# A change to a kernel

A Trainium2 kernel in raw Bass. Each change is traced through the code before it is run; then its result is given, and at the end why.

## The inputs

From the reference program:

~~~python
D_MODEL = 1024
BATCH = 1
SEQ = 256
DEPTH = 1
RET_WIDTH = D_MODEL
RET_HEADS = 8
RET_HEAD_DIM = RET_WIDTH // RET_HEADS
RET_CHUNK = 128
ROPE_BASE = 10000.0
LRU_WIDTH = D_MODEL
LRU_BLOCKS = 8
LRU_BLOCK_DIM = LRU_WIDTH // LRU_BLOCKS
LRU_C = 8.0
CONV_WIDTH = 4
MIX_WIDTH = RET_WIDTH + LRU_WIDTH
IN_SPLITS = (RET_WIDTH, 2 * RET_WIDTH, 3 * RET_WIDTH, 4 * RET_WIDTH, 4 * RET_WIDTH + LRU_WIDTH)
IN_WIDTH = 4 * RET_WIDTH + 2 * LRU_WIDTH
NORM_EPS = 1e-6
D_MIX = D_MODEL
HEAD_DIM = 64
ATTN_WIDTH = D_MIX // 2
CONV_WIDTH_2 = D_MIX // 4
POOL_WIDTH = D_MIX - ATTN_WIDTH - CONV_WIDTH_2
N_ATTN_HEADS = ATTN_WIDTH // HEAD_DIM
POOL_WINDOWS = (2, 4, 8, 16)
N_POOL_GROUPS = len(POOL_WINDOWS)
POOL_GROUP = POOL_WIDTH // N_POOL_GROUPS
CONV_K = 3
MOBA_BLOCK = 256
MOBA_TOP_K = 3
NUM_BUCKETS = 32
MAX_DISTANCE = 1024
D_FF = ((8 * D_MODEL // 3 + 255) // 256) * 256
IN_COLS = 3 * ATTN_WIDTH + 3 * CONV_WIDTH_2 + POOL_WIDTH
DEEPNORM_ALPHA = (2.0 * DEPTH) ** 0.25
def setup_inputs(seed=0):
    out = dict(first_inputs(seed))
    for name, value in second_inputs(seed + 1).items():
        if name != "x":
            out[name + "_2"] = value
    for name, value in third_inputs(seed + 2).items():
        if name != "x":
            out[name + "_3"] = value
    return out
def setup_inputs(seed=0):
    import zlib
    import numpy as np
    out = dict(_drawn_inputs(seed))
    spreads = {}
    factors = {'conv_b': 3.721,
     'gate_a_b': 8.0,
     'gate_x_b': 8.0,
     'mem_norm_3': 8.0,
     'ffn1_norm_3': 5.315,
     'xattn_norm_3': 8.0,
     'ffn2_norm_3': 5.523,
     'rwkv_w1_3': 8.0,
     'rwkv_w2_3': 8.0,
     'rwkv_a0_3': 6.872,
     'rwkv_k_k_3': 8.0,
     'rwkv_k_a_3': 5.341,
     'rwkv_ln_w_3': 6.423,
     'rwkv_ln_b_3': 8.0,
     'gmlp_v_norm_3': 33.467,
     'gmlp_b_s_3': 5.336}
    for name, (base, spread) in spreads.items():
        noise = np.random.default_rng([zlib.crc32(name.encode()), seed]).standard_normal(out[name].shape)
        drawn = base * np.exp(spread * noise) if base else spread * noise
        out[name] = __import__('jax').numpy.asarray(drawn.astype(out[name].dtype))
    for name, factor in factors.items():
        out[name] = (out[name] * factor).astype(out[name].dtype)
    return out
~~~

## The kernel

This version passes the check below. Parts that the changes do not touch are left out, as marked.

~~~python
import math
from contextlib import ExitStack
import numpy as np
import concourse.bass as bass
from concourse import mybir
F32 = mybir.dt.float32
ALU = mybir.AluOpType
ACT = mybir.ActivationFunctionType
AX = mybir.AxisListType
P = 128
T = 256
C = 1024
KB = C // P
# ... lines 14 to 18 left out
EPS = 1e-6
def plan():
# ... lines 21 to 28 stand in the diff
              ("l1_ffn1",) + ffn[1:], ("gm_u", 8, 0), ("gm_v", 8, 0), ("gm_out", 0, 8),
              ("l1_xq", 4, 0), ("l1_xo", 0, 4), ("l1_ffn2",) + ffn[1:]]
# ... lines 31 to 36 left out
PLAN = plan()
N_UNITS = -(-PLAN["end"][0] // UNITS) * UNITS
PARAMS = [("norm_in_g", 8), ("conv_w", 32), ("conv_b", 8), ("gate_a_b", 8), ("gate_x_b", 8),
          ("lru_lambda", 8), ("norm_out_g", 8),
          ("conv_w_2", 6), ("pool_scale_2", 2), ("ln1_g_2", 8), ("ln1_b_2", 8), ("ffn_conv_w_2", 132),
# ... lines 42 to 51 left out
def constants():
# ... lines 53 to 66 left out
    inv = (f(10000.0) ** (-np.arange(0, P, 2, dtype=f) / f(P))).astype(f)
    ang = np.arange(T, dtype=f)[None, :] * inv[:, None]
# ... lines 69 to 126 left out
    def step(self, ins):
        self.n += 1
        ins.then_inc(self.sem, 1)
        self.eng.wait_ge(self.sem, self.n)
# ... lines 131 to 133 left out
        self.S = Sems(nc, ctx)
# ... lines 135 to 140 left out
        self.xn = sb("xn", [P, KB, T])
# ... lines 142 to 148 left out
        self.work = [sb(f"work{i}", [P, KB, T]) for i in range(NWORK)]
# ... lines 150 to 153 left out
        self.pad = sb("pad", [P, KB, T + 4])
# ... lines 155 to 159 left out
    def p(self, name, j=0, n=1):
        return self.par[:, PCOL[name] + j:PCOL[name] + j + n]
    def c(self, name):
        a, b = CCOL[name]
        return self.con[:, a:b]
# ... lines 165 to 170 left out
    def wait_read(self, eng, q, j=None):
        v = q // BANKS + 1
        eng.wait_ge(self.S[f"bank_read{q % BANKS}"], v if j is None else j + v)
# ... lines 174 to 204 left out
def norm_units(c, pe, name, k):
    n0, q0 = PLAN[name]
# ... lines 207 to 209 left out
    pe.wait_ge(c.S["xn_ready"], 8 * NK[k] + 8)
# ... lines 211 to 248 left out
def rms_vector(c, dve, name, out):
    rms_recip(c, dve, NK[name])
    dve.wait_ge(c.S["xg_ready"], 8 * GAINED.index(name) + 8)
    for b in range(KB):
        c.nc.vector.tensor_tensor(out[:, b, :], c.xg[:, b, :], c.rstd[:, 0:T], ALU.mult)\
            .then_inc(c.S["xn_ready"], 1)
def rms_vector_gain(c, dve, k, gain, out, src):
    rms_recip(c, dve, k)
    for b in range(KB):
        c.nc.vector.scalar_tensor_tensor(out=out[:, b, :], in0=src[:, b, :], scalar=c.p(*gain(b)),
                                         in1=c.rstd[:, 0:T], op0=ALU.mult, op1=ALU.mult)\
            .then_inc(c.S["xn_ready"], 1)
def rescaled(c, dve, name, u, out):
    n0, q0 = PLAN[name]
# ... lines 263 to 271 left out
def add_residual(c, dve, name, n, scale, gain=None):
# ... lines 273 to 293 left out
    n0, q0 = PLAN[name]
# ... lines 295 to 323 left out
def swiglu_scalar(c, act, name, f):
    n0, q0 = PLAN[name]
    def body(i, j):
        if i == 0:
            c.wait_read(act, q0)
            src = c.t1[:, 0, :]
        else:
            c.wait_done(act, gu_unit(n0, i), j)
            src = c.bank(q0 + 2 * i)
# ... lines 333 to 340 left out
    n0, q0 = PLAN[name]
# ... lines 342 to 348 left out
        ch.step(c.nc.vector.scalar_tensor_tensor(out=c.t1[:, 0, :], in0=c.th[:, 0, :], scalar=1.0,
                                                 in1=c.t1[:, 0, :], op0=ALU.add, op1=ALU.mult))
# ... lines 351 to 369 left out
NORMS = ["b1_in", "b1_out", "mem", "l0_ffn1", "l0_mix", "l0_x", "l0_ffn2",
# ... lines 371 to 377 left out
def b1_scalar(c, act):
    S, nc, W = c.S, c.nc, c.work
# ... lines 380 to 383 left out
    n0, q0 = PLAN["b1_xlru"]
# ... lines 385 to 390 left out
    nc.scalar.activation(c.small[:, 8:16], c.small[:, 0:8], ACT.Exp, scale=-1.0).then_inc(S["b1_exp"], 1)
# ... lines 392 to 405 left out
    n0, q0 = PLAN["b1_q"]
# ... lines 407 to 413 left out
    n0, q0 = PLAN["b1_v"]
# ... lines 415 to 446 left out
def b1_tensor(c, pe):
    S, nc, W = c.S, c.nc, c.work
# ... lines 449 to 451 left out
        n0, q0 = PLAN["b1_xlru"]
        p_unit(c, pe, n0 + u, q0 + u, c.xn)
    n0, q0 = PLAN["b1_q"]
# ... lines 455 to 477 left out
    n0, q1 = PLAN["b1_v"]
# ... lines 479 to 525 left out
    n0, _ = PLAN["b1_out"]
    pe.wait_ge(S["b1_cen"], 4)
    pe.wait_ge(S["b1_var_read"], 4)
    for u in range(8):
        pe.wait_ge(S["b1_y"] if u < 4 else S["b1_y_lru"], u % 4 + 1)
        src = W[0] if u < 4 else W[7]
        d_unit(c, pe, n0 + u, lambda k: src[:, 2 * (u % 4) + k, :], u == 0, u == 7)
def b1_vector(c, dve, ch):
    S, nc, W = c.S, c.nc, c.work
# ... lines 535 to 537 left out
    v.memset(c.pad[:, :, 0:4], 0.0).then_inc(S["b1_pad"], 1)
# ... lines 539 to 560 left out
    ch.step(v.scalar_tensor_tensor(out=s[:, 40:48], in0=s[:, 40:48], scalar=2.0, in1=s[:, 16:24],
                                   op0=ALU.mult, op1=ALU.add))
# ... lines 563 to 568 left out
    def conv(b):
        _, q0 = PLAN["b1_xlru"]
# ... lines 571 to 573 left out
        for tap in range(1, 4):
# ... lines 575 to 580 left out
    def rotate(u):
        _, q0 = PLAN["b1_q"]
        dst = W[u // 4][:, 2 * (u % 4):2 * (u % 4) + 2, :].rearrange("p a b -> p (a b)")
# ... lines 584 to 589 left out
        v.tensor_tensor(dst, dst, c.t1[:, u % 2, :], ALU.add).then_inc(S["b1_rotated"], 1)
    def decay(n):
# ... lines 592 to 594 left out
        v.scalar_tensor_tensor(out=W[5][:, n, :], in0=tmp[:, 1, :], scalar=1.0, in1=W[5][:, n, :],
                               op0=ALU.add, op1=ALU.mult).then_inc(S["b1_ix"], 1)
        dve.wait_ge(S["b1_gate_ready"], 4 * n + 4)
        ch.step(v.scalar_tensor_tensor(out=W[6][:, n, :], in0=e1, scalar=1.0, in1=th,
                                       op0=ALU.add, op1=ALU.mult))
        ch.step(v.tensor_scalar(W[6][:, n, :], W[6][:, n, :], 1.0, None, ALU.add))
        v.scalar_tensor_tensor(out=W[7][:, n, :], in0=e2, scalar=1.0, in1=tf,
                               op0=ALU.add, op1=ALU.mult).then_inc(S["b1_gate_used"], 1)
# ... lines 603 to 617 left out
    def gate(u):
        dst = W[3 + u // 4][:, 2 * (u % 4):2 * (u % 4) + 2, :].rearrange("p a b -> p (a b)")
# ... lines 620 to 628 left out
        ch.step(v.scalar_tensor_tensor(out=W[0][sl], in0=W[0][sl], scalar=0.5, in1=W[9][sl],
                                       op0=ALU.mult, op1=ALU.mult))
# ... lines 631 to 645 left out
    for p in range(5):
# ... lines 647 to 658 left out
        if p < 4:
            dve.wait_ge(S["b1_mean"], p + 1)
            v.tensor_tensor(W[0][:, 2 * p:2 * p + 2, :].rearrange("p a b -> p (a b)"), c.t1[:, 0, :],
                            c.ps[:, 7, :], ALU.subtract).then_inc(S["b1_cen"], 1)
# ... lines 663 to 675 left out
    S, mm = c.S, c.nc.tensor.matmul
# ... lines 677 to 679 left out
        ins = mm(c.ps[:, 4, 0:T], c.c("mean_c"), c.h[:, b, :], start=b == 0, stop=b == KB - 1)
# ... lines 681 to 684 left out
        ins = mm(c.ps[:, 5, 0:T], c.c("mean_c"), c.sq[:, b, :], start=b == 0, stop=b == KB - 1)
# ... lines 686 to 688 left out
def ln_scalar(c, act, k):
    S = c.S
# ... lines 691 to 695 left out
    n0, q0 = PLAN[("mem_k", "mem_v")[k]]
    for u in range(4):
        c.wait_done(act, n0 + u)
        dst = c.work[8][:, 2 * u:2 * u + 2, :] if k == 0 else \
            token_view(c.work[9])[:, :, u * 256:u * 256 + 256]
        c.read(c.nc.scalar.activation(dst, c.bank(q0 + u).rearrange("p (m t) -> p m t", m=2), ACT.Copy), q0 + u)
def ln_vector(c, dve, k, n, gain, bias, ch):
    S, v = c.S, c.nc.vector
    for b in range(4):
        wait_bank(c, dve, ("b2_out", "b2_ffn")[k], n, b)
        v.scalar_tensor_tensor(
            out=c.h[:, 2 * b:2 * b + 2, :], in0=c.h[:, 2 * b:2 * b + 2, :], scalar=ALPHA,
            in1=c.ps[:, 4 + b, :].rearrange("p (m t) -> p m t", m=2), op0=ALU.mult, op1=ALU.add)\
# ... lines 709 to 711 left out
    for b in range(KB):
        v.tensor_tensor(c.h[:, b, :], c.h[:, b, :], c.ps[:, 4, 0:T], ALU.subtract)\
# ... lines 714 to 716 left out
    for b in range(KB):
        dve.wait_ge(S["ln_sq"], k + 1)
        ch.step(v.scalar_tensor_tensor(out=c.h[:, b, :], in0=c.h[:, b, :], scalar=c.p(gain, b),
                                       in1=c.rstd[:, 0:T], op0=ALU.mult, op1=ALU.mult))
        v.tensor_scalar(c.h[:, b, :], c.h[:, b, :], c.p(bias, b), None, ALU.add).then_inc(S["ln_out"], 1)
def b2_views(c):
    W = c.work
    class V:
# ... lines 725 to 727 left out
        cb, cc, cx, pin = (W[2][:, i:i + 2, :] for i in (0, 2, 4, 6))
        mix = W[3]
        logit = [W[6][:, 2 * i:2 * i + 2, :].rearrange("p a b -> p (a b)")[:, 0:384] for i in range(4)]
        pt = [W[8][:, 2 * i:2 * i + 2, :].rearrange("p a b -> p (a b)")[:, 0:384] for i in range(2)]
        sums = [W[5][:, 2 * i:2 * i + 2, :] for i in range(4)]
        pooled = W[1][:, 4:6, :]
# ... lines 734 to 740 stand in the diff
    pe.wait_ge(S["relb_loaded"], 16)
    pe.wait_ge(S["rstd_ready"], NK["b1_out"] + 1)
    mm(c.ps[0:8, 5, 0:384], c.relb[0:32, :], c.c("bucket_hot")[0:32, :], start=True, stop=True)\
        .then_inc(S["b2_bias_mm"], 1)
    for name in ("b2_k", "b2_v"):
        n0, q0 = PLAN[name]
        for u in range(2):
            p_unit(c, pe, n0 + u, q0 + u, c.h, token_major=name == "b2_v")
        if name == "b2_k":
            rms_tensor(c, pe, NK["mem"])
    pe.wait_ge(S["std_ready"], NK["mem"] + 1)
    _, qq = PLAN["b2_q"]
    pe.wait_ge(S["b2_bias_read"], 1)
    for s in range(11):
        if s < 8:
# ... lines 756 to 759 left out
            if s >= 2:
                pe.wait_ge(S["b2_logit"], s - 1)
# ... lines 762 to 769 stand in the diff
            pr = V.logit[hd % 4]
            pe.wait_ge(S["b2_prob"], hd + 1)
# ... lines 772 to 792 left out
    pe.wait_ge(S["b2_pooled"], 1)
    for b in range(2):
        ins = mm(c.ps[:, 5, b * T:b * T + T], c.wpool[:, b, :], V.pooled[:, b, :], start=True, stop=True)
    ins.then_inc(S["b2_pool_mm"], 1)
    n0, _ = PLAN["b2_out"]
    pe.wait_ge(S["b2_o_read"], 4)
    pe.wait_ge(S["b2_conv"], 1)
    pe.wait_ge(S["b2_pool"], 1)
    for u in range(4):
        d_unit(c, pe, n0 + u, lambda k: V.mix[:, 2 * u + k, :], u == 0, u == 3)
# ... lines 803 to 806 left out
def mem_unit(c, pe, u):
    n0, q0 = PLAN["mem_k" if u < 4 else "mem_v"]
    if u == 0:
        pe.wait_ge(c.S["xn_ready"], 8 * NK["mem"] + 8)
    p_unit(c, pe, n0 + u % 4, q0 + u % 4, c.work[7], token_major=u >= 4)
def b2_scalar(c, act):
    S, nc, V = c.S, c.nc, b2_views(c)
    act.wait_ge(S["mem_loaded"], 16)
    for b in range(4):
        squares(c, NK["mem"], b, c.work[7])
    n0, q0 = PLAN["b2_q"]
    for u in range(2, 6):
# ... lines 819 to 821 left out
        if u < 4:
            dst = (V.q if u < 2 else V.k)[:, 2 * (u % 2):2 * (u % 2) + 2, :]
            src = c.bank(q0 + u).rearrange("p (m t) -> p m t", m=2)
        else:
            dst = V.v[:, :, (u - 4) * 256:(u - 4) * 256 + 256]
            src = c.bank(q0 + u).rearrange("p (m n) -> p m n", m=2)
        c.read(nc.scalar.activation(dst, src, ACT.Copy), q0 + u)
    for s in range(11):
        if s < 8:
            act.wait_ge(S["b2_max"], s + 1)
            lg = V.logit[s % 4]
            nc.scalar.activation(lg[:, 0:P], lg[:, 0:P], ACT.Exp, bias=c.small[:, 2 * s:2 * s + 1],
# ... lines 834 to 842 stand in the diff
            hd = s - 2
# ... lines 844 to 847 left out
        if s >= 4 and s % 2 == 0:
            b = s // 2 - 2
            act.wait_ge(S["b2_o"], 2 * b + 2)
            nc.scalar.activation(V.mix[:, b, :], c.ps[:, 7, 256 * (b % 2):256 * (b % 2) + 256], ACT.Copy)\
                .then_inc(S["b2_o_read"], 1)
    ln_scalar(c, act, 0)
    n0, q0 = PLAN["b2_ffn"]
    def body(i, j):
        for g in range(2):
# ... lines 857 to 860 left out
            for m in range(2):
# ... lines 862 to 864 left out
                nc.scalar.activation(V.cv[2 * g + i % 2][:, m, :],
                                     c.bank(q)[:, m * T:m * T + T], ACT.Identity,
                                     scale=col("ffn_conv_w_2", 88 + blk), bias=col("ffn_conv_b_2", blk))\
                    .then_inc(S["b2_tap0"], 1)
        c.wait_read(act, q0 + 2 * i, j)
        nc.scalar.activation(c.th[:, i % 2, :], V.cv[i % 2].rearrange("p m t -> p (m t)"),
                             ACT.Tanh, scale=0.5).then_inc(S["b2_tanh"], 1)
    ffn_loop(act, body)
    ln_scalar(c, act, 1)
def b2_vector(c, dve, ch):
    S, nc, V = c.S, c.nc, b2_views(c)
    v = nc.vector
    for u in range(2):
        rescaled(c, dve, "b2_q", u, V.q[:, 2 * u:2 * u + 2, :])
    dve.wait_ge(S["b2_bias_mm"], 1)
    v.tensor_tensor(c.relg[0:8, :], c.ps[0:8, 5, 0:384], c.c("future")[0:8, :], ALU.add)\
        .then_inc(S["b2_bias_read"], 1)
    c.wait_read(dve, PLAN["b2_q"][1] + 1)
    rms_vector_gain(c, dve, NK["mem"], lambda b: ("mem_norm_3", b), c.work[7], c.work[7])
# ... lines 884 to 890 stand in the diff
            if s >= 4:
                dve.wait_ge(S["b2_turned"], s - 3)
            v.scalar_tensor_tensor(out=lg, in0=c.ps[:, 4 + s % 2, 0:384], scalar=0.125, in1=bias[:, s, :],
                                   op0=ALU.mult, op1=ALU.add).then_inc(S["b2_logit"], 1)
# ... lines 895 to 900 left out
        if s >= 1:
# ... lines 902 to 905 left out
            ch.step(v.tensor_scalar(lg[:, 0:P], lg[:, 0:P], m[:, 66:67], None, ALU.mult))
# ... lines 907 to 933 stand in the diff
                              ALU.mult)
        ch.step(ins) if b == 0 else ins.then_inc(S["b2_pool"], 1)
    ln_vector(c, dve, 0, PLAN["b2_out"][0] + 3, "ln1_g_2", "ln1_b_2", ch)
    n0, q0 = PLAN["b2_ffn"]
    def body(i, j):
        for g in range(2):
            q = q0 + 2 * i + g
            for tap in (1, 2):
                for m in range(2):
                    blk = 2 * i + m + (22 if g == 0 else 0)
                    k = PCOL["ffn_conv_w_2"] + 44 * (2 - tap) + blk
                    w = c.par[:, k:k + 1] if j is None else c.par[:, bass.ds(at(k, 4, j), 1)]
                    cv = V.cv[2 * g + i % 2][:, m, tap:T]
                    if tap == 1:
# ... lines 948 to 950 left out
                    ins = v.scalar_tensor_tensor(out=cv, in0=c.bank(q)[:, m * T:m * T + T - tap], scalar=w,
                                                 in1=cv, op0=ALU.mult, op1=ALU.add)
                    if g == 0 and tap == 2 and m == 1:
# ... lines 954 to 958 left out
        v.scalar_tensor_tensor(out=c.t1[:, i % 2, :], in0=c.th[:, i % 2, :], scalar=1.0,
                               in1=V.cv[i % 2].rearrange("p m t -> p (m t)"), op0=ALU.add, op1=ALU.mult)\
# ... lines 961 to 986 left out
def xattn_tensor(c, pe, i):
    S, nc, W, mm = c.S, c.nc, c.work, c.nc.tensor.matmul
    norm_units(c, pe, f"l{i}_xq", f"l{i}_x")
    n0, q0 = PLAN[f"l{i}_xq"]
    for u in range(2, 4):
        p_unit(c, pe, n0 + u, q0 + u, c.xn)
    if i == 0:
        for u in range(4):
            c.wait_read(pe, PLAN["mem_k"][1] + u)
# ... lines 996 to 1027 left out
    n0, _ = PLAN[f"l{i}_xo"]
# ... lines 1029 to 1031 left out
def xattn_scalar(c, act, i, r):
    S, nc, W = c.S, c.nc, c.work
    rms_scalar(c, act, NK[f"l{i}_x"], r)
    n0, q0 = PLAN[f"l{i}_xq"]
# ... lines 1036 to 1039 left out
    for s in range(7):
        if s < 4:
            act.wait_ge(S["x_max"], 4 * i + s + 1)
            for n in range(2):
                nc.scalar.activation(W[2][:, 2 * s + n, :], c.bank(q0 + s)[:, n * T:n * T + T], ACT.Exp,
                                     scale=1.0 / 16, bias=c.small[:, 4 * s + n:4 * s + n + 1],
# ... lines 1046 to 1062 left out
    S, W, v, m = c.S, c.work, c.nc.vector, c.small
# ... lines 1064 to 1066 left out
    _, q0 = PLAN[f"l{i}_xq"]
# ... lines 1068 to 1085 left out
    S, W, mm = c.S, c.work, c.nc.tensor.matmul
# ... lines 1087 to 1090 left out
    n0, q1 = PLAN["gm_v"]
# ... lines 1092 to 1105 left out
    n0, _ = PLAN["gm_out"]
# ... lines 1107 to 1110 left out
def gmlp_scalar(c, act, r):
    S, nc, W = c.S, c.nc, c.work
    rms_scalar(c, act, NK["l1_mix"], r)
    n1, q1 = PLAN["gm_u"]
    for u in range(8):
        dst = W[4 + u // 4][:, 2 * (u % 4):2 * (u % 4) + 2, :]
        if u < 2:
            c.wait_read(act, q1 + u)
            nc.scalar.activation(dst, dst, ACT.Gelu_apprx_tanh).then_inc(S["gm_u_first"], 1)
# ... lines 1120 to 1123 left out
    n0, q0 = PLAN["gm_v"]
    for u in range(8):
        c.wait_done(act, n0 + u)
        bank = c.bank(q0 + u).rearrange("p (m n) -> p m n", m=2)
        dst = [W[n][:, :, :].rearrange("p a b -> p (a b)")[:, u * 256:u * 256 + 256] for n in range(2)]
        nc.scalar.activation(dst[0], bank[:, 0, :], ACT.Gelu_apprx_tanh).then_inc(S["gm_v0"], 1)
# ... lines 1130 to 1137 left out
def gmlp_vector(c, dve, ch, gain):
    S, W, v, m = c.S, c.work, c.nc.vector, c.small
# ... lines 1140 to 1147 left out
    ch.step(v.tensor_reduce(m[:, 0:2], m[:, 16:32].rearrange("p (n u) -> p n u", n=2), AX.X, ALU.add))
    v.tensor_scalar(m[:, 2:4], m[:, 0:2], 1.0 / 2048, EPS, ALU.mult, ALU.add).then_inc(S["gm_ms"], 1)
# ... lines 1150 to 1156 left out
    for g in range(16):
# ... lines 1158 to 1163 left out
        v.scalar_tensor_tensor(out=sv.rearrange("p (n t) -> p n t", n=2),
# ... lines 1165 to 1168 left out
                               op0=ALU.mult, op1=ALU.add).then_inc(S["gm_sv_read"], 1)
# ... lines 1170 to 1173 left out
DECAY_SCALE = math.exp(-0.5)
def rw_views(c):
    W = c.work
    class V:
        bonus = c.pad[:, :, 0:T]
        vt, kt, bt = (token_view(w) for w in (c.sq, c.xn, W[3]))
        lora1 = c.table[:, :, 0:288]
        lora_wa = c.t1[:, :, :].rearrange("p a b -> p (a b)")
        lora_g = c.hid[:, :, :].rearrange("p a b -> p (a b)")
        lora_gt = c.th[:, :, :].rearrange("p a b -> p (a b)")[0:32, :]
# ... lines 1184 to 1189 stand in the diff
               c.t1[:, :, :].rearrange("p a b -> p (a b)").rearrange("p (i t) -> p i t", i=8)]
        sa = [c.std, c.rstd]
        state = c.hid[:, 0, :].rearrange("p (b i) -> p b i", b=8)
# ... lines 1193 to 1223 left out
def rw_tensor(c, pe):
    S, nc, W, V, mm = c.S, c.nc, c.work, rw_views(c), c.nc.tensor.matmul
    tr = nc.tensor.transpose
    rms_tensor(c, pe, NK["l0_mix"])
    for i, name in enumerate(("rw_r", "rw_k", "rw_v")):
        n0, q0 = PLAN[name]
        for u in range(4):
# ... lines 1231 to 1234 left out
            if i == 2 and u == 1:
                pe.wait_ge(S["rw_kk_sq"], 1)
                for b in range(KB):
                    ins = mm(c.ps[:, 4 + b // 2, (b % 2) * T:(b % 2) * T + T], c.c("sum_h"), c.xn[:, b, :],
# ... lines 1239 to 1251 left out
    for b in range(KB):
        o = slice(b * P, b * P + P)
        b0 = 4 * (1 - b % 2)
        if b > 1:
            pe.wait_ge(S["rw_z_read"], 3 * b - 3)
# ... lines 1257 to 1261 left out
    pe.wait_ge(S["rw_z_read"], 24)
    _, qv = PLAN["rw_v"]
# ... lines 1264 to 1270 stand in the diff
                ins = mm(c.ps[:, 4 + b // 2, (b % 2) * T:(b % 2) * T + T], c.c("sum_h"), W[6][:, b, :],
                         start=True, stop=True)
            ins.then_inc(S["rw_rk_sum"], 1)
        pe.wait_ge(S[ready[0]], ready[1])
        for g in range(4):
            if turn >= 4:
                pe.wait_ge(S["rw_turn_read"], turn - 3)
            for r in range(4):
                b, n = 4 * (g % 2) + r, g // 2
                ins = tr(c.ps[:, turn % 4, r * P:r * P + P], src[:, b, n * P:n * P + P], c.c("ident"))
# ... lines 1281 to 1288 stand in the diff
            pe.wait_ge(S["rw_x0_read"], 2)
# ... lines 1290 to 1293 left out
        for g in range(4):
            for r in range(4):
                _, e, b = rw_head(4 * g + r)
                rows = slice(64 * e, 64 * e + 64)
# ... lines 1298 to 1303 stand in the diff
                ins = tr(c.ps[:, 4 + g, r * P:r * P + P], V.low[:, 4 * g + r, :], c.c("ident"))
# ... lines 1305 to 1310 left out
        for l in range(1, 6):
            for g in range(4):
                pe.wait_ge(S["rw_inv"], vec_step(n, "x", l - 1, g))
                for r in range(4):
                    ins = mm(c.ps[:, 4 + g, r * P:r * P + P], V.low[:, 4 * g + r, :], V.inv[:, 4 * g + r, :],
                             start=True, stop=True)
                ins.then_inc(S["rw_inv_mm"], 1)
            for g in range(4):
# ... lines 1319 to 1323 left out
                if l < 5:
                    for r in range(4):
# ... lines 1326 to 1331 stand in the diff
                if j == 0:
# ... lines 1333 to 1344 left out
        for i in range(16):
            hd, e, b = rw_head(i)
            mm(c.ps[:, e, b * 64:b * 64 + 64], V.gk[:, i, :], V.vt[:, n, hd * 64:hd * 64 + 64],
               start=b == 0, stop=False, skip_group_check=True)
        for cc in range(2):
            ci = 2 * n + cc
            rows = slice(64 * cc, 64 * cc + 64)
# ... lines 1352 to 1356 left out
            def y_intra(hd):
                i = RW_PROBLEM[hd]
                return mm(c.ps[half(hd % 2), 4, cols(hd)], V.vt[rows, n, hd * 64:hd * 64 + 64],
# ... lines 1360 to 1363 left out
            def y_state(hd):
                e = hd % 2
                return mm(c.ps[half(e), 7 - 2 * e, cols(hd)], V.state[half(e), hd // 2, :],
                          W[7][half(e), hd // 2, tk], start=True, stop=True)
            def rhs(hd):
                e = hd % 2
                return mm(c.ps[rows, e, cols(hd)], W[0][half(e), hd // 2, tk], V.state[half(e), hd // 2, :],
                          start=False, stop=True, skip_group_check=True)
            def solve(hd):
                e = hd % 2
                return mm(c.ps[rows, 2 + e, cols(hd)], V.inv[rows, RW_PROBLEM[hd], rows],
                          V.x0[rows, e, cols(hd)], start=True, stop=True)
            def s_kv(hd):
                return mm(c.ps[half(hd % 2), 6, cols(hd)], V.kt[rows, n, hd * 64:hd * 64 + 64],
                          V.vt[rows, n, hd * 64:hd * 64 + 64], start=hd < 2, stop=False, skip_group_check=True)
            def s_sa(hd):
                return mm(c.ps[half(hd % 2), 6, cols(hd)], V.bt[rows, n, hd * 64:hd * 64 + 64],
# ... lines 1381 to 1388 left out
            if cc:
                pe.wait_ge(S["rw_x0_read"], ci)
            for b in range(8):
                other = 2 * b + 1 - cc
# ... lines 1393 to 1398 left out
            for b in range(8):
                y_state(2 * b + cc)
# ... lines 1401 to 1406 left out
            if ci < 3:
                for b in range(8):
                    s_kv(2 * b + cc)
# ... lines 1410 to 1419 left out
    pe.wait_ge(S["rw_x0_read"], 4)
# ... lines 1421 to 1433 stand in the diff
        pe.wait_ge(S["rw_out"], u + 1)
        d_unit(c, pe, n0 + u, lambda k: W[7][:, 2 * u + k, :], u == 0, u == 3)
def rw_scalar(c, act, r):
    S, nc, W, V = c.S, c.nc, c.work, rw_views(c)
    A = nc.scalar.activation
    rms_scalar(c, act, NK["l0_mix"], r)
    for i, name in enumerate(("rw_r", "rw_k", "rw_v")):
        n0, q0 = PLAN[name]
        dst = (W[7], W[1], W[2])[i]
        for u in range(4):
# ... lines 1444 to 1447 left out
            c.read(A(dst[:, 2 * u:2 * u + 2, :], c.bank(q0 + u).rearrange("p (m t) -> p m t", m=2),
                     ACT.Copy), q0 + u)
            if i == 2 and u == 0:
                act.wait_ge(S["rw_kk"], 8)
                A(c.xn[:, :, :], W[0][:, :, :], ACT.Square).then_inc(S["rw_kk_sq"], 1)
            if i == 2 and u == 2:
                act.wait_ge(S["rw_kk_sum"], 1)
                for g in range(4):
                    A(c.xn[:, 2 * g:2 * g + 2, :], c.ps[:, 4 + g, :].rearrange("p (m t) -> p m t", m=2),
                      ACT.Sqrt).then_inc(S["rw_norm"], 1)
    act.wait_ge(S["rw_lora_mm"], 1)
    A(c.sq[0:64, 0, :], c.ps[0:64, 4, 0:T], ACT.Tanh).then_inc(S["rw_lora_act"], 1)
    A(c.sq[64:128, 0, :], c.ps[64:128, 4, 0:T], ACT.Copy).then_inc(S["rw_lora_act"], 1)
    A(c.sq[:, 3, :], c.ps[:, 5, 0:T], ACT.Tanh, scale=0.5).then_inc(S["rw_lora_g"], 1)
    A(c.sq[0:32, 4, :], c.ps[0:32, 6, 0:T], ACT.Tanh, scale=0.5).then_inc(S["rw_lora_g"], 1)
    for b in range(KB):
        b0 = 4 * (1 - b % 2)
        act.wait_ge(S["rw_z_mm"], b + 1)
        A(W[3][:, b, :], c.ps[:, b0, 0:T], ACT.Sigmoid, bias=c.p("rwkv_w0_3", b)).then_inc(S["rw_z_read"], 1)
        A(W[4][:, b, :], c.ps[:, b0 + 1, 0:T], ACT.Sigmoid, bias=c.p("rwkv_a0_3", b)).then_inc(S["rw_z_read"], 1)
        A(W[5][:, b, :], c.ps[:, b0 + 2, 0:T], ACT.Copy).then_inc(S["rw_z_read"], 1)
    for turn in range(12):
# ... lines 1470 to 1486 stand in the diff
            act.wait_ge(S["rw_low_mm"], 4 * n + g + 1)
            A(V.low[:, 4 * g:4 * g + 4, :], c.ps[:, g, :].rearrange("p (r t) -> p r t", r=4), ACT.Copy)\
                .then_inc(S["rw_low"], 1)
        for cc in range(2):
            ci = 2 * n + cc
            rows = slice(64 * cc, 64 * cc + 64)
            act.wait_ge(S["rw_x0"], ci + 1)
            A(V.x0[rows, :, :], c.ps[rows, 0:2, :], ACT.Copy).then_inc(S["rw_x0_read"], 1)
            act.wait_ge(S["rw_sa"], ci + 1)
            for e in range(2):
                A(V.sa[e][rows, :], c.ps[rows, 2 + e, :], ACT.Copy, scale=-1.0).then_inc(S["rw_sa_read"], 1)
            act.wait_ge(S["rw_y"], ci + 1)
            A(W[7][:, :, ci * 64:ci * 64 + 64], c.ps[:, 4, :].rearrange("p (b t) -> p b t", b=8), ACT.Copy)\
                .then_inc(S["rw_y_read"], 1)
# ... lines 1501 to 1508 stand in the diff
    S, W, V, v = c.S, c.work, rw_views(c), c.nc.vector
    def mix(i, m, b):
        v.scalar_tensor_tensor(out=W[1 + i][:, b, :], in0=W[0][:, b, :],
                               scalar=c.p("rwkv_mu_3", 8 * m + b), in1=c.xn[:, b, :],
                               op0=ALU.mult, op1=ALU.add).then_inc(S["rw_mix"], 1)
    rms_recip(c, dve, NK["l0_mix"])
    dve.wait_ge(S["xg_ready"], 8 * GAINED.index("l0_mix") + 8)
    for b in range(KB):
        v.tensor_tensor(c.xn[:, b, :], c.xg[:, b, :], c.rstd[:, 0:T], ALU.mult).then_inc(S["xn_ready"], 1)
        dve.wait_ge(S["xn_ready"], 8 * NK["l0_mix"] + b + 1)
        ch.step(v.tensor_scalar(W[0][:, b, 0:1], c.xn[:, b, 0:1], -1.0, None, ALU.mult))
        ch.step(v.tensor_tensor(W[0][:, b, 1:T], c.xn[:, b, 0:T - 1], c.xn[:, b, 1:T], ALU.subtract))
        mix(0, 0, b)
    for i, m in ((1, 2), (2, 3), (3, 1), (4, 4), (5, 5)):
        for b in range(KB):
            mix(i, m, b)
# ... lines 1525 to 1531 left out
    for g in range(4):
        sl = (slice(None), slice(2 * g, 2 * g + 2), slice(None))
        dve.wait_ge(S["rw_norm"], g + 1)
        ch.step(v.tensor_scalar(c.xn[sl], c.xn[sl], 1e-12, None, ALU.max))
        ch.step(v.reciprocal(c.xn[sl], c.xn[sl]))
        ch.step(v.tensor_tensor(W[0][sl], W[0][sl], c.xn[sl], ALU.mult))
    dve.wait_ge(S["rw_lora_g"], 2)
    v.tensor_scalar(c.sq[:, 1, :], c.sq[:, 3, :], 1.0, 0.5, ALU.add, ALU.mult).then_inc(S["rw_lora_act"], 1)
    v.tensor_scalar(c.sq[0:32, 2, :], c.sq[0:32, 4, :], 1.0, 0.5, ALU.add, ALU.mult)\
# ... lines 1541 to 1544 left out
    for b in range(KB):
        dve.wait_ge(S["rw_z_read"], 3 * b + 2)
        ch.step(v.tensor_tensor_scan(c.xn[:, b, :], c.c("reset"), W[3][:, b, :], 0.0, ALU.mult, ALU.add))
        ins = v.tensor_tensor(W[3][:, b, :], c.xn[:, b, :], W[3][:, b, :], ALU.subtract)
# ... lines 1549 to 1552 left out
        ch.step(v.tensor_scalar(W[6][:, b, :], W[4][:, b, :], -1.0, c.p("rwkv_k_a_3", b), ALU.add, ALU.mult))
        ch.step(v.scalar_tensor_tensor(out=W[1][:, b, :], in0=W[6][:, b, :], scalar=1.0,
                                       in1=W[1][:, b, :], op0=ALU.add, op1=ALU.mult))
        ch.step(v.tensor_tensor(W[4][:, b, :], W[4][:, b, :], W[0][:, b, :], ALU.mult))
        v.scalar_tensor_tensor(out=W[6][:, b, :], in0=W[7][:, b, :], scalar=c.p("rwkv_r_k_3", b),
# ... lines 1558 to 1572 stand in the diff
    dve.wait_ge(S["rw_rk_sum"], 1)
    for g in range(4):
        v.tensor_tensor(V.bonus[:, 2 * g:2 * g + 2, :], c.ps[:, 4 + g, :].rearrange("p (m t) -> p m t", m=2),
                        W[2][:, 2 * g:2 * g + 2, :], ALU.mult).then_inc(S["rw_bonus"], 1)
    def four(name):
        return c.c(name).rearrange("p (a t) -> p a t", a=1).to_broadcast([P, 4, P])
# ... lines 1579 to 1585 stand in the diff
        for g in range(4):
            dve.wait_ge(S["rw_inv_mm"], pe_step(n, "z", 0, g))
            v.tensor_tensor(rw_z4(V, g), bank(4 + g), four("level1"), ALU.mult).then_inc(S["rw_inv"], 1)
        for g in range(4):
            dve.wait_ge(S["rw_inv"], vec_step(n, "z", 0, g))
            v.tensor_tensor(V.inv[:, 4 * g:4 * g + 4, :], four("ident"), rw_z4(V, g), ALU.subtract)\
                .then_inc(S["rw_inv"], 1)
        for g in range(4):
            dve.wait_ge(S["rw_inv_mm"], pe_step(n, "zt", 0, g))
            v.tensor_tensor(V.invt[:, 4 * g:4 * g + 4, :], four("ident"), bank(g), ALU.subtract)\
                .then_inc(S["rw_inv"], 1)
        for l in range(1, 6):
# ... lines 1598 to 1601 left out
            for g in range(4):
                q4, x4 = V.inv[:, 4 * g:4 * g + 4, :], V.invt[:, 4 * g:4 * g + 4, :]
                dve.wait_ge(S["rw_inv_mm"], pe_step(n, "q", l, g))
                v.tensor_tensor(q4, q4, bank(g), ALU.subtract).then_inc(S["rw_inv"], 1)
                if l < 5:
                    dve.wait_ge(S["rw_inv_mm"], pe_step(n, "x", l, g))
                    v.tensor_tensor(x4, x4, bank(4 + g), ALU.subtract).then_inc(S["rw_inv"], 1)
        dve.wait_ge(S["rw_inv_mm"], pe_step(n, "q", 5, 3))
        for j, (mask, dst) in enumerate((("before", None), ("upto", None), ("upto", None))):
            for g in range(4):
                dve.wait_ge(S["rw_mat_mm"], 12 * n + 4 * j + g + 1)
                dst = (V.gk[:, 4 * g:4 * g + 4, :], V.rb[:, 4 * g:4 * g + 4, :], rw_z4(V, g))[j]
                v.tensor_tensor(dst, bank((4 + g) if j == 1 else g), four(mask), ALU.mult)\
                    .then_inc(S["rw_mat"], 1)
        for cc in range(2):
            ci = 2 * n + cc
            if ci < 3:
                dve.wait_ge(S["rw_s"], ci + 1)
                end = V.pend[:, :, ci:ci + 1].to_broadcast([P, 8, 64])
                ch.step(v.tensor_tensor(V.state, V.state, c.ps[:, 6, :].rearrange("p (b i) -> p b i", b=8),
                                        ALU.add))
                v.tensor_tensor(V.state, V.state, end, ALU.mult).then_inc(S["rw_state"], 1)
                dve.wait_ge(S["rw_state"], ci + 1)
            dve.wait_ge(S["rw_y_read"], ci + 1)
            for e in range(2):
                half = slice(64 * e, 64 * e + 64)
# ... lines 1628 to 1642 stand in the diff
            ch.step(v.scalar_tensor_tensor(out=W[7][:, b, :], in0=W[7][:, b, :], scalar=c.p("rwkv_ln_w_3", b),
                                           in1=W[2][:, b, :], op0=ALU.mult, op1=ALU.mult))
            ch.step(v.scalar_tensor_tensor(out=W[7][:, b, :], in0=W[7][:, b, :], scalar=c.p("rwkv_ln_b_3", b),
                                           in1=V.bonus[:, b, :], op0=ALU.add, op1=ALU.add))
# ... lines 1647 to 1692 left out
def build(nc, x, params, consts, late_consts, stream, decay, gates, rel_bias, w_pool, bias_rows, mem, lora1,
          lora_wa, lora_g, spatial, spatial_b, out):
    with ExitStack() as ctx:
        c = Ctx(nc, ctx, None)
        S = c.S
        block = ctx.enter_context(nc.Block())
        @block.sync
        def _(sp):
            sp.dma_start(c.h[:, :, :], x).then_inc(S["x_loaded"], 16)
            sp.dma_start(c.par[:, :], params).then_inc(S["par_loaded"], 16)
            for s in range(UNITS):
                sp.dma_start(c.ring[:, s, :], stream[s]).then_inc(S[f"unit_loaded{s}"], 16)
            with sp.Fori(1, N_UNITS // UNITS) as r:
                for s in range(UNITS):
                    unit = sp.snap(r * UNITS + s)
# ... lines 1708 to 1716 stand in the diff
            act.dma_start(c.con[:, N_COMMON:consts.shape[1]], consts[:, N_COMMON:]).then_inc(S["con_loaded"], 16)
            act.dma_start(c.table[:, :, :], decay).then_inc(S["decay_loaded"], 16)
# ... lines 1719 to 1735 left out
        def _(pool):
# ... lines 1737 to 1739 left out
            pool.dma_start(c.work[7][:, :, :], mem).then_inc(S["mem_loaded"], 16)
# ... lines 1741 to 1750 left out
            pool.wait_ge(S["b2_pooled"], 1)
            pool.dma_start(c.con[:, N_COMMON:N_COMMON + N_LATE], late_consts).then_inc(S["late_loaded"], 16)
            V = rw_views(c)
            pool.wait_ge(S["h_ready"], HR["l0_ffn1"])
            pool.dma_start(V.lora1, lora1).then_inc(S["lora_loaded"], 16)
# ... lines 1756 to 1761 stand in the diff
                           spatial_b.rearrange("(a n) -> a n", a=1).to_broadcast([P, 2048]))\
                .then_inc(S["gm_loaded"], 16)
# ... lines 1764 to 1766 left out
def p_units(w):
    n = w.shape[1] // 256
    return [u for u in w.reshape(KB, P, n, 256).transpose(2, 1, 0, 3).reshape(n, P, UNIT)]
def d_units(w):
    n = w.shape[0] // 256
    return [u for u in w.reshape(n, 2, P, C).transpose(0, 2, 1, 3).reshape(n, P, UNIT)]
def ffn_units(w_in, w_out, gate_first=True):
    g, u, d = p_units(w_in[:, :FF]), p_units(w_in[:, FF:]), d_units(w_out)
# ... lines 1775 to 1781 left out
def kernel(**inputs):
# ... lines 1783 to 1787 left out
    units = []
    for i in (4, 0, 1, 2, 3, 5):
# ... lines 1790 to 1796 stand in the diff
        units += ffn_units(a["ffn1_w_in_3"][i], a["ffn1_w_out_3"][i])
        if i == 0:
            units += p_units(a["rwkv_w_rkv_3"][0]) + d_units(a["rwkv_w_o_3"][0])
        else:
            uv = a["gmlp_w_uv_3"][0]
            units += p_units(uv) + d_units(a["gmlp_w_o_3"][0])
        units += p_units(a["xattn_wq_3"][i]) + d_units(a["xattn_wo_3"][i])
        units += ffn_units(a["ffn2_w_in_3"][i], a["ffn2_w_out_3"][i])
    while len(units) < N_UNITS:
        units.append(np.zeros((P, UNIT), np.float32))
    arrays = {"stream": np.stack(units)}
# ... lines 1808 to 1840 left out
~~~

## The check

Each version is built for the chip and then run in the instruction-level simulator with its race detector on. The run must end, and the outputs must be finite and agree with the reference within bounds. A version can fail by a data race, a semaphore race, a deadlock, NaN or inf, wrong values, a read of memory that it has not written, or a refusal by the build. The simulator fills memory that was never written with NaN and refuses most reads of bytes that still belong to an earlier tile.

## Change 1, to the kernel above

~~~diff
--- before.py
+++ after.py
@@ -21,8 +21,8 @@
     ffn = ("ffn", 2 * FFI, FFI)
     stages = [("b1_xlru", 4, 0), ("b1_q", 4, 0), ("b1_k", 4, 0), ("b1_v", 4, 0), ("b1_gret", 4, 0),
               ("b1_glru", 4, 0), ("b1_out", 0, 8),
-              ("b2_q", 2, 0), ("b2_k", 2, 0), ("b2_v", 2, 0), ("b2_cb", 1, 0), ("b2_cc", 1, 0),
-              ("b2_cx", 1, 0), ("b2_pin", 1, 0), ("b2_out", 0, 4), ("mem_k", 4, 0),
+              ("b2_q", 2, 0), ("b2_k", 2, 0), ("b2_v", 2, 0), ("b2_pin", 1, 0), ("b2_cc", 1, 0),
+              ("b2_cx", 1, 0), ("b2_cb", 1, 0), ("b2_out", 0, 4), ("mem_k", 4, 0),
               ("b2_ffn",) + ffn[1:], ("mem_v", 4, 0), ("l0_ffn1",) + ffn[1:],
               ("rw_r", 4, 0), ("rw_k", 4, 0), ("rw_v", 4, 0), ("rw_out", 0, 4),
               ("l0_xq", 4, 0), ("l0_xo", 0, 4), ("l0_ffn2",) + ffn[1:],
@@ -734,7 +734,7 @@
         conv = W[1][:, 6:8, :]
         cv = [W[4][:, 2 * i:2 * i + 2, :] for i in range(4)]
     return V
-B2_UNITS = ["b2_cb", "b2_cc", "b2_cx", "b2_pin"]
+B2_UNITS = {1: "b2_pin", 2: "b2_cc", 4: "b2_cx", 6: "b2_cb"}
 def b2_tensor(c, pe):
     S, nc, V, mm = c.S, c.nc, b2_views(c), c.nc.tensor.matmul
     norm_units(c, pe, "b2_q", "b1_out")
@@ -762,8 +762,8 @@
             mm(c.ps[:, 4 + s % 2, 0:P], V.q[e:e + 64, b, 0:P], V.k[e:e + 64, b, 0:P], start=True, stop=True)
             mm(c.ps[:, 4 + s % 2, P:P + T], V.q[e:e + 64, b, P:T], V.k[e:e + 64, b, :],
                start=True, stop=True).then_inc(S["b2_scores"], 1)
-        if 1 <= s < 5:
-            n0, q0 = PLAN[B2_UNITS[s - 1]]
+        if s in B2_UNITS:
+            n0, q0 = PLAN[B2_UNITS[s]]
             p_unit(c, pe, n0, q0, c.h)
         if 2 <= s < 10:
             hd = s - 2
@@ -834,9 +834,9 @@
                                  accum_out=c.small[:, 32 + 2 * s:33 + 2 * s]).then_inc(S["b2_exp"], 1)
             nc.scalar.activation(lg[:, P:384], lg[:, P:384], ACT.Exp, bias=c.small[:, 2 * s + 1:2 * s + 2],
                                  accum_out=c.small[:, 33 + 2 * s:34 + 2 * s]).then_inc(S["b2_exp"], 1)
-        if 1 <= s < 5:
-            n, q = PLAN[B2_UNITS[s - 1]]
-            dst = (V.cb, V.cc, V.cx, V.pin)[s - 1]
+        if s in B2_UNITS:
+            n, q = PLAN[B2_UNITS[s]]
+            dst = {1: V.pin, 2: V.cc, 4: V.cx, 6: V.cb}[s]
             c.wait_done(act, n)
             c.read(nc.scalar.activation(dst, c.bank(q).rearrange("p (m t) -> p m t", m=2), ACT.Copy), q)
         if 2 <= s < 10:
@@ -884,7 +884,47 @@
     bias = c.table
     dve.wait_ge(S["bias_loaded"], 32)
     m = c.small
+    def moving_sum(i):
+        sh, src = 2 ** i, V.sums[i - 1] if i else V.pin
+        if i == 0:
+            c.wait_read(dve, PLAN["b2_pin"][1])
+        ch.step(v.tensor_copy(V.sums[i][:, :, 0:sh], src[:, :, 0:sh]))
+        ch.step(v.tensor_tensor(V.sums[i][:, :, sh:T], src[:, :, sh:T], src[:, :, 0:T - sh], ALU.add))
+    def pool_mixer():
+        inv = c.c("pool_inv").rearrange("p (m t) -> p m t", m=2)
+        for i in range(4):
+            e = 64 * (i % 2)
+            ch.step(v.tensor_tensor(V.pooled[e:e + 64, i // 2, :], V.sums[i][e:e + 64, i // 2, :],
+                                    inv[e:e + 64, i // 2, :], ALU.mult))
+        v.tensor_tensor(V.pooled, V.pooled, V.pin, ALU.subtract).then_inc(S["b2_pooled"], 1)
+    def conv_mixer(b):
+        if b == 0:
+            c.wait_read(dve, PLAN["b2_cc"][1])
+            c.wait_read(dve, PLAN["b2_cx"][1])
+            ch.step(v.tensor_tensor(c.pad[:, 0:2, 3:3 + T], V.cc, V.cx, ALU.mult))
+        ch.step(v.tensor_scalar(V.conv[:, b, :], c.pad[:, b, 1:1 + T], c.p("conv_w_2", b), None, ALU.mult))
+        for tap in (1, 2):
+            ch.step(v.scalar_tensor_tensor(out=V.conv[:, b, :], in0=c.pad[:, b, 1 + tap:1 + tap + T],
+                                           scalar=c.p("conv_w_2", 2 * tap + b), in1=V.conv[:, b, :],
+                                           op0=ALU.mult, op1=ALU.add))
+    def conv_out():
+        c.wait_read(dve, PLAN["b2_cb"][1])
+        v.tensor_tensor(V.mix[:, 4:6, :], V.conv, V.cb, ALU.mult).then_inc(S["b2_conv"], 1)
     for s in range(9):
+        if s == 3:
+            moving_sum(0)
+            moving_sum(1)
+        if s == 4:
+            moving_sum(2)
+            moving_sum(3)
+        if s == 5:
+            pool_mixer()
+        if s == 6:
+            conv_mixer(0)
+        if s == 7:
+            conv_mixer(1)
+        if s == 8:
+            conv_out()
         if s < 8:
             lg = V.logit[s % 4]
             dve.wait_ge(S["b2_scores"], s + 1)
@@ -907,27 +947,6 @@
             v.tensor_scalar(lg[:, P:384], lg[:, P:384], m[:, 67:68], None, ALU.mult)\
                 .then_inc(S["b2_prob"], 1)
             dve.wait_ge(S["b2_prob"], hd + 1)
-    for name in B2_UNITS:
-        c.wait_read(dve, PLAN[name][1])
-    ch.step(v.tensor_tensor(c.pad[:, 0:2, 3:3 + T], V.cc, V.cx, ALU.mult))
-    for b in range(2):
-        ch.step(v.tensor_scalar(V.conv[:, b, :], c.pad[:, b, 1:1 + T], c.p("conv_w_2", b), None, ALU.mult))
-        for tap in (1, 2):
-            ch.step(v.scalar_tensor_tensor(out=V.conv[:, b, :], in0=c.pad[:, b, 1 + tap:1 + tap + T],
-                                           scalar=c.p("conv_w_2", 2 * tap + b), in1=V.conv[:, b, :],
-                                           op0=ALU.mult, op1=ALU.add))
-    v.tensor_tensor(V.mix[:, 4:6, :], V.conv, V.cb, ALU.mult).then_inc(S["b2_conv"], 1)
-    src = V.pin
-    for i, sh in enumerate((1, 2, 4, 8)):
-        ch.step(v.tensor_copy(V.sums[i][:, :, 0:sh], src[:, :, 0:sh]))
-        ch.step(v.tensor_tensor(V.sums[i][:, :, sh:T], src[:, :, sh:T], src[:, :, 0:T - sh], ALU.add))
-        src = V.sums[i]
-    inv = c.c("pool_inv").rearrange("p (m t) -> p m t", m=2)
-    for i in range(4):
-        e = 64 * (i % 2)
-        ch.step(v.tensor_tensor(V.pooled[e:e + 64, i // 2, :], V.sums[i][e:e + 64, i // 2, :],
-                                inv[e:e + 64, i // 2, :], ALU.mult))
-    v.tensor_tensor(V.pooled, V.pooled, V.pin, ALU.subtract).then_inc(S["b2_pooled"], 1)
     dve.wait_ge(S["b2_pool_mm"], 1)
     for b in range(2):
         ins = v.tensor_scalar(V.mix[:, 6 + b, :], c.ps[:, 5, b * T:b * T + T], c.p("pool_scale_2", b), None,
@@ -1184,6 +1203,7 @@
         low = W[2][:, :, :].rearrange("p a b -> p (a b)").rearrange("p (i t) -> p i t", i=16)
         inv = W[6][:, :, :].rearrange("p a b -> p (a b)").rearrange("p (i t) -> p i t", i=16)
         tab = c.table[:, :, :].rearrange("p a b -> p (a b)")
+        grow = tab[:, 0:2048].rearrange("p (a b) -> p a b", a=KB)
         invt = tab[:, 0:2048].rearrange("p (i t) -> p i t", i=16)
         x0 = tab[:, 2048:3072].rearrange("p (h n) -> p h n", h=2)
         zed = [c.th[:, :, :].rearrange("p a b -> p (a b)").rearrange("p (i t) -> p i t", i=8),
@@ -1264,7 +1284,7 @@
     for u in range(4):
         c.wait_read(pe, qv + u)
     turn = 0
-    for src, ready in ((W[2], ("rw_z_read", 24)), (W[1], ("rw_kt_ready", 1)), (W[4], ("rw_tilde", 2))):
+    for src, ready in ((W[2], ("rw_z_read", 24)), (W[4], ("rw_tilde", 2)), (W[1], ("rw_pool", 1))):
         if turn == 4:
             for b in range(KB):
                 pe.wait_ge(S["rw_rk"], b + 1)
@@ -1281,8 +1301,7 @@
             ins.then_inc(S["rw_turned"], 1)
             turn += 1
     pe.wait_ge(S["rw_turn_read"], 12)
-    pe.wait_ge(S["rw_tilde"], 4)
-    pe.wait_ge(S["rw_bonus"], 4)
+    pe.wait_ge(S["rw_tilde"], 3)
     for n in range(2):
         tok = slice(n * P, n * P + P)
         if n:
@@ -1298,6 +1317,7 @@
                 ins = mm(c.ps[:, g, r * P:r * P + P], W[0][rows, b, tok], W[4][rows, b, tok],
                          start=True, stop=True)
             ins.then_inc(S["rw_low_mm"], 1)
+        pe.wait_ge(S["rw_bonus"], 4)
         for g in range(4):
             pe.wait_ge(S["rw_low"], 4 * n + g + 1)
             for r in range(4):
@@ -1326,6 +1346,7 @@
                         ins = mm(c.ps[:, 4 + g, r * P:r * P + P], rw_z(V, 4 * g + r),
                                  V.invt[:, 4 * g + r, :], start=True, stop=True)
                     ins.then_inc(S["rw_inv_mm"], 1)
+        pe.wait_ge(S["rw_pool"], 2)
         for j, (x, y) in enumerate(((1, 0), (4, 7), (1, 7))):
             for g in range(4):
                 bank = (4 + g) if j == 1 else g
@@ -1421,13 +1442,15 @@
     for b in range(KB):
         ins = mm(c.ps[:, b // 2, (b % 2) * T:(b % 2) * T + T], c.c("mean_h"), W[7][:, b, :],
                  start=True, stop=True)
-    ins.then_inc(S["rw_mean"], 1)
+        if b % 2:
+            ins.then_inc(S["rw_mean"], 1)
     pe.wait_ge(S["rw_y_read"], 4)
     for b in range(KB):
         pe.wait_ge(S["rw_cen_sq"], b // 2 + 1)
         ins = mm(c.ps[:, 4 + b // 2, (b % 2) * T:(b % 2) * T + T], c.c("mean_h"), W[6][:, b, :],
                  start=True, stop=True)
-    ins.then_inc(S["rw_var"], 1)
+        if b % 2:
+            ins.then_inc(S["rw_var"], 1)
     n0, _ = PLAN["rw_out"]
     pe.wait_ge(S["rw_gn_std"], 4)
     for u in range(4):
@@ -1470,17 +1493,16 @@
         if turn == 4:
             act.wait_ge(S["rw_before"], 1)
             A(W[3][:, :, :], W[3][:, :, :], ACT.Exp, scale=-DECAY_SCALE).then_inc(S["rw_exp"], 1)
+            A(V.grow, c.xn[:, :, :], ACT.Exp, scale=DECAY_SCALE).then_inc(S["rw_exp"], 1)
             act.wait_ge(S["rw_rk_sum"], 1)
             A(W[6][:, :, :], c.xn[:, :, :], ACT.Exp, scale=-DECAY_SCALE).then_inc(S["rw_exp"], 1)
-            act.wait_ge(S["rw_tilde"], 1)
-            A(W[3][:, :, :], c.xn[:, :, :], ACT.Exp, scale=DECAY_SCALE).then_inc(S["rw_exp"], 1)
         n, h = turn // 2 % 2, turn % 2
-        dst = (V.vt, V.kt, V.bt)[turn // 4]
+        dst = (V.vt, V.bt, V.kt)[turn // 4]
         act.wait_ge(S["rw_turned"], turn + 1)
         if turn == 4:
+            act.wait_ge(S["rw_tilde"], 2)
+        if turn == 8:
             act.wait_ge(S["rw_exp"], 3)
-        if turn == 8:
-            act.wait_ge(S["rw_tilde"], 4)
         A(dst[:, n, h * 512:h * 512 + 512], c.ps[:, turn % 4, :], ACT.Copy).then_inc(S["rw_turn_read"], 1)
     for n in range(2):
         for g in range(4):
@@ -1501,8 +1523,8 @@
     for g in range(4):
         act.wait_ge(S["rw_cen"], g + 1)
         A(W[6][:, 2 * g:2 * g + 2, :], W[7][:, 2 * g:2 * g + 2, :], ACT.Square).then_inc(S["rw_cen_sq"], 1)
-    act.wait_ge(S["rw_var"], 1)
     for g in range(4):
+        act.wait_ge(S["rw_var"], g + 1)
         A(W[2][:, 2 * g:2 * g + 2, :], c.ps[:, 4 + g, :].rearrange("p (m t) -> p m t", m=2), ACT.Sqrt,
           bias=c.eps[:, 2:3]).then_inc(S["rw_gn_std"], 1)
 def rw_vector(c, dve, ch, gain):
@@ -1558,15 +1580,11 @@
                                in1=W[1][:, b, :], op0=ALU.mult, op1=ALU.mult).then_inc(S["rw_rk"], 1)
     dve.wait_ge(S["rw_exp"], 1)
     v.tensor_tensor(W[0][:, :, :], W[0][:, :, :], W[3][:, :, :], ALU.mult).then_inc(S["rw_tilde"], 1)
+    dve.wait_ge(S["rw_exp"], 2)
+    v.tensor_tensor(W[4][:, :, :], W[4][:, :, :], V.grow, ALU.mult).then_inc(S["rw_tilde"], 1)
+    v.memset(V.state, 0.0).then_inc(S["rw_tilde"], 1)
     dve.wait_ge(S["rw_exp"], 3)
-    v.tensor_tensor(W[1][:, :, :], W[1][:, :, :], W[3][:, :, :], ALU.mult).then_inc(S["rw_kt_ready"], 1)
-    dve.wait_ge(S["rw_kt_ready"], 1)
-    v.tensor_tensor(W[4][:, :, :], W[4][:, :, :], W[3][:, :, :], ALU.mult).then_inc(S["rw_tilde"], 1)
-    dve.wait_ge(S["rw_exp"], 2)
     ch.step(v.tensor_copy(V.pend, W[6][:, :, CHUNK - 1:T:CHUNK]))
-    v.tensor_tensor(W[7][:, :, :], W[7][:, :, :], W[6][:, :, :], ALU.mult).then_inc(S["rw_tilde"], 1)
-    dve.wait_ge(S["rw_tilde"], 3)
-    v.memset(V.state, 0.0).then_inc(S["rw_tilde"], 1)
     _, qv = PLAN["rw_v"]
     for u in range(4):
         c.wait_read(dve, qv + u)
@@ -1579,7 +1597,8 @@
     def bank(g):
         return c.ps[:, g, :].rearrange("p (r t) -> p r t", r=4)
     dve.wait_ge(S["rw_turn_read"], 12)
-    dve.wait_ge(S["rw_tilde"], 4)
+    dve.wait_ge(S["rw_tilde"], 3)
+    dve.wait_ge(S["rw_pool"], 2)
     for n in range(2):
         if n:
             dve.wait_ge(S["rw_y"], 2)
@@ -1628,15 +1647,15 @@
                 y = W[7][half, :, ci * 64:ci * 64 + 64]
                 v.tensor_tensor(y, y, c.ps[half, 7 - 2 * e, :].rearrange("p (b t) -> p b t", b=8), ALU.add)\
                     .then_inc(S["rw_y_add"], 1)
-    dve.wait_ge(S["rw_mean"], 1)
     dve.wait_ge(S["rw_y_add"], 8)
     for g in range(4):
+        dve.wait_ge(S["rw_mean"], g + 1)
         y = W[7][:, 2 * g:2 * g + 2, :]
         v.tensor_tensor(y, y, c.ps[:, g, :].rearrange("p (m t) -> p m t", m=2), ALU.subtract)\
             .then_inc(S["rw_cen"], 1)
-    dve.wait_ge(S["rw_cen_sq"], 1)
     for g in range(4):
         sl = (slice(None), slice(2 * g, 2 * g + 2), slice(None))
+        dve.wait_ge(S["rw_cen_sq"], g + 1)
         dve.wait_ge(S["rw_gn_std"], g + 1)
         ch.step(v.reciprocal(W[2][sl], W[2][sl]))
         for b in (2 * g, 2 * g + 1):
@@ -1708,9 +1727,10 @@
                     sp.wait_ge(S[f"unit_done{s}"], r)
                     sp.dma_start(c.ring[:, s, :], stream[bass.ds(unit, 1)].rearrange("a p n -> (a p) n"))\
                         .then_inc(S[f"unit_loaded{s}"], 16)
-            sp.wait_ge(S["xn_ready"], 8 * len(NORMS))
-            sp.dma_start(out, c.h[:, :, :]).then_inc(S["out_stored"], 16)
-            sp.wait_ge(S["out_stored"], 16)
+            for i in range(2):
+                sp.wait_ge(S["xn_ready"], 8 * len(NORMS) - 4 + 4 * i)
+                sp.dma_start(out[:, 4 * i:4 * i + 4, :], c.h[:, 4 * i:4 * i + 4, :]).then_inc(S["out_stored"], 16)
+            sp.wait_ge(S["out_stored"], 32)
         @block.scalar
         def _(act):
             act.dma_start(c.con[:, 0:N_COMMON], consts[:, 0:N_COMMON]).then_inc(S["common_loaded"], 16)
@@ -1756,6 +1776,13 @@
             pool.dma_start(V.lora_wa, lora_wa).then_inc(S["lora_loaded"], 16)
             pool.dma_start(V.lora_g, lora_g[0:P, :]).then_inc(S["lora_loaded"], 16)
             pool.dma_start(V.lora_gt, lora_g[P:160, :]).then_inc(S["lora_loaded"], 16)
+            W = c.work
+            pool.wait_ge(S["rw_rk"], 8)
+            pool.wait_ge(S["rw_exp"], 2)
+            nc.gpsimd.tensor_tensor(W[1][:, :, :], W[1][:, :, :], V.grow, ALU.mult).then_inc(S["rw_pool"], 1)
+            pool.wait_ge(S["rw_exp"], 3)
+            nc.gpsimd.tensor_tensor(W[7][:, :, :], W[7][:, :, :], W[6][:, :, :], ALU.mult)\
+                .then_inc(S["rw_pool"], 1)
             pool.wait_ge(S["h_ready"], HR["l0_xo"])
             pool.dma_start(c.work[2][:, :, :], spatial).then_inc(S["gm_loaded"], 16)
             pool.dma_start(c.work[3][:, :, :].rearrange("p a b -> p (a b)"),
@@ -1790,7 +1817,8 @@
         units += p_units(cut[i])
     units += d_units(a["w_out"])
     w2 = a["w_in_2"][0]
-    units += p_units(w2) + d_units(a["w_out_2"][0])
+    mixers = p_units(w2)
+    units += mixers[:6] + [mixers[9], mixers[7], mixers[8], mixers[6]] + d_units(a["w_out_2"][0])
     mem_units = p_units(a["mem_w_kv_3"])
     units += mem_units[:4] + ffn_units(a["w_up_2"][0], a["w_down_2"][0], False) + mem_units[4:]
     for i in range(2):
~~~

### Trace

1. Hunks in order.
   - `plan` and `B2_UNITS`: the projection order becomes pin, cc, cx, cb at s = 1, 2, 4, 6, on both PE and ACT.
   - b2 vector: the sums, pool and conv work moves into the head loop; buffers `W[5]`, `W[1]`, `c.pad`, `W[3]`.
   - `V.grow`: a new view of `c.table` columns 0:2048, the same bytes as `invt`.
   - rw tensor: transposes run W[2], W[4], W[1]; `rw_tilde` 4 becomes 3; the `rw_bonus` wait moves below the low matmuls; a `rw_pool` wait is added.
   - `rw_mean` and `rw_var` count per bank, 1 to 4.
   - rw scalar: the exps are reordered, and `bt` is written before `kt`.
   - rw vector: two products are removed, and `memset` of `V.state` moves earlier.
   - output DMA in two halves; two GpSimd products; host unit order.

2. Unit order. The old units 6, 7, 8, 9 were cb, cc, cx, pin. The host emits `mixers[9], mixers[7], mixers[8], mixers[6]`, which is pin, cc, cx, cb and equals the new stages. PE, ACT and the stream agree, and the plan keeps its length.

3. Can the head loop deadlock? At s=3 DVE waits for pin, which ACT reads at s=1 after `b2_max` 2. At s=6 it waits for cx, read at ACT s=4 after `b2_max` 5. At s=8 it waits for cb, read at ACT s=6 after `b2_max` 7. The line that increments `b2_max` is left out, but one increment per DVE trip is the only rate that fits `act.wait_ge(S["b2_max"], s + 1)`, so these waits look to earlier trips. PE at s=6 waits for `b2_prob` 5, made in DVE trip 5. No cycle appears in the printed lines.

4. Mixer data. `moving_sum(0)` reads pin; each later sum reads the one before, each behind `ch.step`. The pool mixer at s=5 follows all four sums. `conv_mixer(0)` waits for cc and cx; block 1 follows at s=7; `conv_out` waits for cb. The earlier `b2_pooled` also releases the `late_consts` DMA over `c.con[:, N_COMMON:...]` while heads remain. Which constants stand there is left out (`CCOL`). `pool_inv` itself is read before that increment, and `bucket_hot` and `future` before the loop. Nothing can be decided beyond that.

5. `grow`. ACT writes it at turn 4, after `rw_lora_mm` and, in its own queue, after the waits for `rw_z_mm`, so PE has finished with `lora1`, which shares the table. DVE reads it behind `rw_exp` 2, and GpSimd reads it behind `rw_exp` 2. The first `invt` write by DVE comes after `dve.wait_ge(S["rw_pool"], 2)`, so GpSimd has finished reading by then. GpSimd operands are all SBUF, which is legal.

6. GpSimd products. `W[1]` waits `rw_rk` 8, the last DVE read of W[1] and W[7]. `W[7]` times `W[6]` waits `rw_exp` 3. Transposes of W[1] wait `rw_pool` 1. The matrices that read W[7] sit behind `pe.wait_ge(S["rw_pool"], 2)`. `inv`, which lies on W[6], is written by DVE after that same count. These are closed.

7. Token copies. `bt` lies on `W[3]`, which DVE reads for tilde 1; ACT waits `rw_tilde` 2 at turn 4. `kt` lies on `c.xn`, read by the exps; ACT waits `rw_exp` 3 at turn 8. `V.state` lies on `c.hid`, where `lora_g` was. Its memset follows `rw_exp` 2, which ACT issues after all its `rw_z_mm` waits, so PE is past `lora_g`.

8. What did the removed pre-loop `pe.wait_ge(S["rw_bonus"], 4)` order? First, banks 4 to 7: DVE reads `c.ps[:, 4 + g, :]` for the bonus, and PE later writes `c.ps[:, 4 + g, ...]` with `tr(... V.low ...)`. The moved wait stands just before that loop, so the banks stay protected.

9. Second, the bonus also reads `W[2][:, 2 * g:2 * g + 2, :]`. The view is `low = W[2][...]` with 16 problems of 128 columns, so `V.low[:, 4 * g:4 * g + 4, :]` is 512 columns, exactly blocks 2g and 2g+1 of W[2]. ACT writes it with `A(V.low[:, 4 * g:4 * g + 4, :], c.ps[:, g, :]..., ACT.Copy)` after only `act.wait_ge(S["rw_low_mm"], 4 * n + g + 1)`. Before, `rw_low_mm` came after the PE wait for bonus 4. Now `rw_low_mm` for n=0 is incremented above that wait.

10. Is there another path from bonus to that write? For n=0, g=0, ACT needs `rw_low_mm` 1. PE reaches it after `rw_turn_read` 12 and `rw_tilde` 3. The third tilde increment is the `V.state` memset, issued by DVE before `dve.wait_ge(S["rw_exp"], 3)`, before the pend copy, the `qv` waits, the `rw_rk_sum` wait and the bonus itself. `rw_turn_read` 12 needs `rw_turned` 12, which needs `rw_pool` 1, which needs `rw_rk` 8 and `rw_exp` 2; none of these needs the bonus. ACT's own waits in the turn loop are `rw_before`, `rw_rk_sum`, `rw_turned`, `rw_tilde` 2 and `rw_exp` 3. None is incremented by the bonus or behind a wait for it. The loop head and ACT's low write are printed without a gap. Four PE lines after `if n:` and its `rw_x0_read` wait are left out; no printed line there waits for the bonus.

11. Does queue order help? The reader is DVE and the writer ACT. The Trainium skill's architecture overview says the engines run in parallel and synchronize only through semaphores. So the ACT write of `low` and the DVE read of `W[2]` are unordered. DVE would usually be well ahead, since transposes and copies take time, but a race detector judges ordering. For n=1 the access is ordered, because PE has passed the moved wait.

12. Group norm tail. `rw_mean` g+1 marks bank g whole and PE's reads of W[7] blocks 2g, 2g+1 done, so the in-place subtraction is safe and touches a different bank from PE's next write. `rw_var` g+1 does the same for the Sqrt. `rw_cen_sq` g+1 guards the W[7] rewrite. PE's variance writes to banks 5 and 7 come after `rw_cen_sq` 1, itself after `rw_y_add` 8.

13. Output. The two halves wait `xn_ready` 8·len−4 and 8·len, and the last wait is 32, reached only when both DMAs complete.

14. Weighing. The products, the copies into `bt` and `kt`, the per-bank counts and the unit order all close on printed waits. The unclosed access is ACT's first `V.low` write against DVE's bonus read of W[2], left open when the `rw_bonus` wait moved for the banks alone. The values would probably come out right, so the forecast is a data race on W[2] reported by the detector.

Verdict before the run: it fails with a data race (chance of passing: 8 in 100).

### Result

The version failed with a data race.

~~~text
RaceCondition: Single-core race (core 0)
WRITE(sb_work2) without proper synchronization with prior op READ(sb_work2) which is DVE instruction #681, but this WRITE is only synchronized with DVE instructions through #679.
Prior Instruction I-7944 : DVE TensorTensor wait:S[rw_rk_sum]>=1 out=[dt.float32@sb_pad_set:[[2080, 128], [260, 2], [1, 256]]] in=[dt.float32@ps_set+2048:[[4096, 128], [1, 512]], dt.float32@sb_work2_set:[[2048, 128], [1, 512]]] op=AluOpType.mult  update:S[rw_bonus]++1
Current Instruction I-706 : ACT Activation wait:S[rw_low_mm]>=1 out=[dt.float32@sb_work2_set:[[2048, 128], [1, 512]]] in=[dt.float32@ps_set:[[4096, 128], [1, 512]], 0, 1, 0] func=ActivationFunctionType.Copy  update:S[rw_low]++1
~~~

## Trying a fix

Steps 9 to 11 found this fault: I-706 is ACT's first `V.low` copy, I-7944 a DVE bonus product, and ACT is ordered only through #679, before #681. ACT must wait for each group's `rw_bonus`, which keeps PE's moved wait where it is.

~~~diff
--- before.py
+++ after.py
@@ -1508,4 +1508,5 @@
         for g in range(4):
             act.wait_ge(S["rw_low_mm"], 4 * n + g + 1)
+            act.wait_ge(S["rw_bonus"], g + 1)
             A(V.low[:, 4 * g:4 * g + 4, :], c.ps[:, g, :].rearrange("p (r t) -> p r t", r=4), ACT.Copy)\
                 .then_inc(S["rw_low"], 1)
~~~

Bonus g reads blocks 2g and 2g+1 of `W[2]`, the bytes that `V.low` group g covers, so a count of g+1 orders every such write after its reader. The bonus needs `rw_exp` 3, the value reads and `rw_rk_sum`, none of which needs `low`, so no cycle arises. In the second round the wait is already met. The remaining risk is a later fault hidden by this one, in the group norm tail or the split output, or at a left-out line. Chance of passing: 86 in 100.

The patched version passed the check.

The run confirms that the wait on `rw_bonus` closes the reported race and that no later fault shows; the patched version was not run on a chip. It cures the fault. It gives up only the overlap of each first-round `V.low` copy with the bonus product on the same blocks; the four groups of low matmuls may still start before the bonus.

## Why change 1 failed

The Trainium skill's architecture overview gives the rule: engines synchronize only through semaphores, and unsynchronized access to the same memory is a real hazard. Before the change, PE waited for the whole bonus ahead of the matmuls that increment `rw_low_mm`, so ACT's wait on that count covered the bonus too. The values on a chip could be wrong if ACT got there first; how likely that is was not run.

The trace in hindsight. Steps 9 and 10 decided it. The result settles the doubt about the omitted PE lines after `if n:`: nothing there ordered the pair. Steps 3 and 4 leaned on unseen `b2_max` and `CCOL` lines; the patched version, which differs from the failing one by one line, passed the simulator's check with those places as they stand. Step 11's guess that DVE would usually be ahead was not run.

To carry over. When a wait is moved later to guard one resource, list every buffer that the instructions covered by the awaited count read or write, and check each engine that had been ordered through the old position, here ACT by way of `rw_low_mm`.
